# One layer with two gated linear mixers and routed expert lookup

A Trainium2 kernel in Tile, and a series of changes to it. Each change is traced through the code, then its result is given.

The kernel projects eight prompt tiles and one sample tile, keeps the results in DRAM scratch, and runs two recurrent mixers tile by tile. `out_proj` and `route` then score the product keys of each group of tiles, and `select` picks 16 experts per head on VectorE and ScalarE. The tiles in `DENSE` multiply by all 128 blocks of experts under a gate matrix, with operands split into high and low F32R parts; the other tiles fetch rows of `u` and `v` by indirect DMA from GpSimd. Generators interleaved by `weave` set the order of the code, and the slots of each tag together with tracked dependencies order the engines. The pool `dv` takes over the bytes of `rt` and `gx` after `rctx.close()`, with `reuse_waits="tile"`.

## The inputs

The reference program's inputs, by name, type and shape:

~~~text
x_prompt: float32 [1, 1024, 1024]
x_sample: float32 [1, 32, 1024]
state_gla: float32 [1, 1, 4, 64, 128]
state_gdn: float32 [1, 1, 4, 128, 128]
state_gdn_conv: float32 [1, 1, 3, 1536]
norm_mix_w: float32 [1, 1024]
w_in: float32 [1, 1024, 3608]
gla_w_gk2: float32 [1, 16, 256]
gla_b_gk: float32 [1, 256]
gla_norm_w: float32 [1, 128]
gdn_conv_w: float32 [1, 4, 1536]
gdn_a_log: float32 [1, 4]
gdn_dt_bias: float32 [1, 4]
gdn_norm_w: float32 [1, 128]
w_out: float32 [1, 1024, 1024]
norm_ffn_w: float32 [1, 1024]
peer_wq: float32 [1, 1024, 2048]
peer_k1: float32 [1, 8, 128, 128]
peer_k2: float32 [1, 8, 128, 128]
peer_u: float32 [1, 16384, 1024]
peer_v: float32 [1, 16384, 1024]
norm_final_w: float32 [1024]
~~~

## The kernel

This version passes the check below. Parts that the changes do not touch are left out, as marked.

~~~python
from contextlib import ExitStack, nullcontext
from itertools import chain
import numpy as np
import concourse.bass as bass
import concourse.tile as tile
from concourse import mybir
from concourse._compat import with_exitstack
from concourse.masks import make_identity
F32 = mybir.dt.float32
F32R = mybir.dt.float32r
I32 = mybir.dt.int32
U8 = mybir.dt.uint8
U16 = mybir.dt.uint16
BF16 = mybir.dt.bfloat16
AF = mybir.ActivationFunctionType
ALU = mybir.AluOpType
AX = mybir.AxisListType
P = 128
D = 1024
KB = D // P
SEQ = 1024
DEC = 32
NT = SEQ // P
EPS = 1e-6
NEG = -3.0e38
TOPK = 16
NCAND = 50
LENS = [16, 8, 5, 4, 3, 2, 2, 2]
OFFS = [0, 16, 24, 29, 33, 36, 38, 40, 42, 43, 44, 45, 46, 47, 48, 49]
PROJ = [[0, 1, "S"], [2, 3, 4], [5, 6, 7]]
GROUPS = [[0], [1, "S"], [2, 3], [4, 5], [6, 7]]
DENSE = [2, 3, 4, 5]
CB = 4
OB = 2
SB = {"s_w2k_128": 9, "s_w1k_256": 4, "s_w1k_64": 6, "s_qh": 2}
COMING = {1: [0, 1], 2: [2, 3]}
CP = 2
BGN = [0, 0, 14, 14, 14, 14, 14, 14, 14]
GORD = [2, 3, 4, 5]
GN = 2
WB = 2
UB = 3
VB = 5
NG = NT + 1 - len(DENSE)
WDB = 3
EARLY = [0, 1, "S"]
SP0 = 2
W2 = 10
TM = 4
GT = 32
def bc(ap, shape):
    return ap.to_broadcast(shape)
@with_exitstack
def layer_kernel(ctx: ExitStack, tc: tile.TileContext, A: dict):
    nc = tc.nc
    mm = nc.tensor.matmul
    const = ctx.enter_context(tc.tile_pool(name="const", bufs=1))
    dram = ctx.enter_context(tc.tile_pool(name="dram", bufs=1, space=bass.MemoryType.DRAM))
    psum = ctx.enter_context(tc.tile_pool(name="psum", bufs=1, space=bass.MemoryType.PSUM))
    gs = ctx.enter_context(tc.tile_pool(name="gs", bufs=1, side="right"))
    rctx = ExitStack()
    rt = rctx.enter_context(tc.tile_pool(name="rt", bufs=1))
    mctx = ExitStack()
    mc = mctx.enter_context(tc.tile_pool(name="mc", bufs=1))
    mx = mctx.enter_context(tc.tile_pool(name="mx", bufs=1))
    nbank = [0]
    def bank(name, stream=None):
        if stream is None:
            nbank[0] += 1
            stream = ("rt", "gla", "rt", "gla", "gdA", "gdB")[nbank[0] % 6]
        return psum.tile([P, 512], F32, name=name, tag=stream, bufs=1 if stream in ("gdA", "gdB") else 2)
    def mixer_tables():
        tc.keep_in_program_order(nc.scalar.preload_act_table_set("natural_log_exp_and_others"))
    mixer_tables()
    ident = const.tile([P, P], F32, name="ident")
    make_identity(nc, ident)
    ones = const.tile([P, P], F32, name="ones")
    nc.gpsimd.memset(ones, 1.0)
    eps = const.tile([P, 1], F32, name="eps")
    nc.vector.memset(eps, EPS)
    tri = mc.tile([P, P], F32, name="tri")
    nc.gpsimd.memset(tri, 1.0)
    nc.gpsimd.affine_select(out=tri, in_=tri, pattern=[[1, P]], base=0, channel_multiplier=-1,
                            compare_op=ALU.is_ge, fill=0.0)
    stc = mc.tile([P, P], F32, name="stc")
    nc.gpsimd.memset(stc, 1.0)
    nc.gpsimd.affine_select(out=stc, in_=stc, pattern=[[-1, P]], base=-1, channel_multiplier=1,
                            compare_op=ALU.is_ge, fill=0.0)
    iota128 = const.tile([P, P], F32, name="iota128")
    nc.gpsimd.iota(iota128, pattern=[[1, P]], base=0, channel_multiplier=0,
                   allow_small_or_imprecise_dtypes=True)
    offs = const.tile([P, 15], F32, name="offs")
    for q in range(15):
        nc.gpsimd.memset(offs[:, q:q + 1], float(OFFS[q + 1]))
    noffs = const.tile([P, 15], F32, name="noffs")
    nc.vector.tensor_scalar(noffs, offs, -1.0, 1.0, op0=ALU.mult, op1=ALU.add)
    def row_bcast(name, src, n, pool):
        t = pool.tile([P, n], F32, name=name)
        nc.sync.dma_start(t, bass.AP(tensor=src.tensor, offset=src.offset, ap=[[0, P], [1, n]]))
        return t
    def ntok(t):
        return DEC if t == "S" else P
    xres, h2d, xdram = {}, {}, {}
    MD = sum(ntok(t) for t in DENSE)
    dcol = {t: i * P for i, t in enumerate(DENSE)}
    h2Td = dram.tile([P, KB, MD], F32, name="h2Td")
    where, d_sm, d_qk, d_cv, d_tm = {}, [], [], [], []
    for g, ts in enumerate(PROJ):
        for i, t in enumerate(ts):
            where[t] = g, i
        n = i * P + ntok(t)
        d_sm.append(dram.tile([64, n], F32, name=f"d_sm{g}"))
        d_qk.append(dram.tile([P, 4, n], F32, name=f"d_qk{g}"))
        d_cv.append(dram.tile([P, 12, n], F32, name=f"d_cv{g}"))
        d_tm.append(dram.tile([3, n, 512], F32, name=f"d_tm{g}"))
    gd = dram.tile([P, P // CB, MD // GT, CB * GT], F32, name="gd")
    def rms_scale(x, n, pool):
        ss = pool.tile([P, 1], F32, name="rs_ss", bufs=3)
        if pool.name == "rt":
            junk = rt.tile([P, D], BF16, name="rs_junk", tag="T")
        elif pool.name == "dv":
            junk = dn.tile([P, D], BF16, name="rs_junk", tag="w", bufs=3)
        else:
            junk = gp.tile([P, D], F32, name="rs_junk", tag="vg", bufs=VB)
        nc.scalar.activation(junk[:n], x, AF.Square, accum_out=ss[:n])
        return inverse_rms(ss, n, pool)
    def inverse_rms(ss, n, pool):
        r = pool.tile([P, 1], F32, name="rs_r", bufs=3)
        nc.scalar.activation(r[:n], ss[:n], AF.Ln, bias=eps[:n], scale=1.0 / D)
        nc.scalar.activation(r[:n], r[:n], AF.Exp, scale=-0.5)
        return r
    def transpose_rows(dst, off, src, n, halves=(0, 1), stream=None):
        for half in halves:
            p = bank("ptr", stream)
            for j in range(4):
                b = (half * 4 + j if len(halves) == 2 else j) * P
                nc.tensor.transpose(p[:, j * P:j * P + n], src[:n, b:b + P],
                                    ident[:n, :n])
            nc.scalar.copy(dst[:, half * 4:half * 4 + 4, off:off + n],
                           p.rearrange("p (j t) -> p j t", j=4)[:, :, :n])
    def col(t):
        return SEQ if t == "S" else t * P
    def split(hi, lo, x):
        nc.scalar.copy(hi, x)
        nc.vector.tensor_tensor(lo, x, hi.bitcast(F32), op=ALU.subtract)
        return hi, lo
    def mm3(out, a, b, first, last, **kw):
        mm(out, a[0], b[0], start=first, stop=False, **kw)
        mm(out, a[1], b[0], start=False, stop=False, **kw)
        mm(out, a[0], b[1], start=False, stop=last, **kw)
    aA, egA, nrA = [], [], []
    for g, ts in enumerate(PROJ):
        aA.append(mc.tile([P, len(ts), 4], F32, name=f"aA{g}"))
        egA.append(mc.tile([P, len(ts), 12], F32, name=f"egA{g}"))
        nrA.append(mc.tile([P, len(ts), 20], F32, name=f"nrA{g}"))
    def pieces(g):
        ts = PROJ[g]
        nf = sum(t != "S" for t in ts)
        return [(0, nf, P)] + [(nf, nf + 1, DEC)] * (nf < len(ts))
    def frame_gates(g, p1, smT, dtb, nexa):
        ni = len(PROJ[g])
        a, eg = aA[g], egA[g]
        sm = p1.tile([P, ni, 8], F32, name="sm")
# ... lines 164 to 172 left out
        x = p1.tile(S3, F32, name="gx")
        nc.vector.tensor_tensor(x, sm[:, :, 0:4], bc(dtb[:, None, :], S3), op=ALU.add)
        e = p1.tile(S3, F32, name="ge")
        nc.vector.scalar_tensor_tensor(e, x, -1.0, x, op0=ALU.mult, op1=ALU.min)
        nc.scalar.activation(e, e, AF.Exp)
        ib = p1.tile(S3, F32, name="ib")
# ... lines 179 to 192 left out
    def frame_norms(g, p1, ss, ib):
# ... lines 194 to 197 left out
        ln = p1.tile([P, ni, 8], F32, name="lnn")
# ... lines 199 to 207 left out
    def project(g):
        tiles = PROJ[g]
        ni = len(tiles)
        N = (ni - 1) * P + ntok(tiles[-1])
# ... lines 212 to 215 left out
        def pbank(name):
            turn[0] += 1
            return bank(name, streams[turn[0] % len(streams)])
        xin = []
        for t in tiles:
            x = rt.tile([P, D], F32, name="x", tag="xr", bufs=2)
            nc.sync.dma_start(x[:ntok(t)], A["xs"] if t == "S" else A["xp"][t * P:(t + 1) * P, :])
            xin.append(x)
            if t == tiles[0]:
                nmix = rt.tile([P, D], F32, name="nmix", tag="wqb", bufs=4)
                nc.sync.dma_start(nmix, bass.AP(tensor=A["nmix"].tensor, offset=A["nmix"].offset, ap=[[0, P], [1, D]]))
        hh = p1.tile([P, KB, 3 * P], F32R, name="hh")
        hl = p1.tile([P, KB, 3 * P], F32R, name="hl")
        def chunk(src):
            w = rt.tile(list(src.shape), F32, name="w", tag="wqb", bufs=4)
            nc.sync.dma_start(w, src)
            wh = p1.tile(list(src.shape), F32R, name="wh", tag="wh", bufs=WB)
            wl = p1.tile(list(src.shape), F32R, name="wl", tag="wl", bufs=WB)
            return split(wh, wl, w)
        for i, t in enumerate(tiles):
            n, x = ntok(t), xin[i]
            ss = p1.tile([P, 1], F32, name="ss", bufs=2)
            junk = rt.tile([P, D], BF16, name="rs_junk", tag="T")
# ... lines 239 to 251 left out
        def by_channel(src):
            p = pbank("pcm")
            for kh in range(2):
                w = chunk(src[kh])
                for a, b in ((w[0], hh), (w[0], hl), (w[1], hh)):
                    for k in range(4):
                        mm(p[:, :N], a[:, k], b[:, kh * 4 + k, :N], start=b is hh and a is w[0] and kh + k == 0,
                           stop=a is w[1] and kh * 4 + k == KB - 1)
            return p
        def row_tile():
            return p1.tile([P, 3 * P], F32, name="row", bufs=2)
        if first:
            cw = pk["cw"] = p1.tile([P, 12, 4], F32, name="cw")
            nc.sync.dma_start(cw, A["convw"])
            pk["gw"] = p1.tile([P, 2, P], F32, name="gw")
# ... lines 267 to 269 left out
            pk["hist"] = p1.tile([P, 12, 3], F32, name="hist")
            nc.vector.memset(pk["hist"], 0.0)
            pk["tails"] = p1.tile([P, 12, 3], F32, name="tails")
# ... lines 273 to 284 left out
        ss = p1.tile([P, ni, 8], F32, name="ssn")
# ... lines 286 to 288 left out
        def norms():
            b, sq = sqs.pop(0)
            pn = bank("pn", "rt")
            for i, t in enumerate(tiles):
                n, o = ntok(t), i * P + (3 if t == "S" else 0)
                mm(pn[:n, i:i + 1], sq[:, o:o + n], ones[:, 0:1], start=True, stop=True)
            for i0, i1, n in pieces(g):
                nc.scalar.copy(ss[:n, i0:i1, b], pn[:n, i0:i1])
            if b == 7:
                frame_norms(g, p1, ss, ib)
        for u in range(16):
# ... lines 300 to 310 left out
            L = N + 3 if sample else N
            ci = p1.tile([P, 3 * P + 3], F32, name="ci", bufs=1)
# ... lines 313 to 326 left out
            if b < 8:
                sq = p1.tile([P, 3 * P], F32, name="sq", bufs=1)
# ... lines 329 to 334 left out
        for u in range(6):
# ... lines 336 to 350 left out
            for i, t in enumerate(tiles):
                n = ntok(t)
                o = p1.tile([P, 256], F32, name="o", bufs=OB)
# ... lines 354 to 368 left out
    def inputs(t):
        n = ntok(t)
        g, c0 = where[t][0], where[t][1] * P
        sml = mtile(t, [64, n], "sml", bufs=2)
        nc.sync.dma_start(sml, d_sm[g][:, c0:c0 + n])
        nc.vector.memset(sml[32:33], 1.0)
        qk = mtile(t, [P, 4, n], "qk", bufs=2)
        nc.sync.dma_start(qk, d_qk[g][:, :, c0:c0 + n])
        cv = mtile(t, [P, 12, n], "cv", bufs=2)
        nc.sync.dma_start(cv, d_cv[g][:, :, c0:c0 + n])
        mixT[t] = rt.tile([P, KB, n], F32, name="mixT", tag="mixS" if t == "S" else "mixT", bufs=1 if t == "S" else 3)
        return gdn_free(t, cv), gla(t, qk, sml[:33])
    def by_token(t, c):
        n = ntok(t)
        g, c0 = where[t][0], where[t][1] * P
        x = mx.tile([P, 512], F32, name=f"tm{c}", tag="tm", bufs=TM)
        nc.sync.dma_start(x[:n], d_tm[g][c, c0:c0 + n, :])
        return x
    def mtile(t, shape, name, tag=None, bufs=1):
        if t != "S":
            return mx.tile(shape, F32, name=name, tag=tag or name, bufs=bufs)
        tag = "s_" + (f"{tag}_{int(np.prod(shape[1:]))}" if tag in ("w1k", "w2k") else name)
        return sp.tile(shape, F32, name=name, tag=tag, bufs=SB.get(tag, 1))
    def out_proj(tiles):
        for t in tiles:
            xres[t] = rt.tile([P, D], F32, name="xr", bufs=2)
            nc.sync.dma_start(xres[t][:ntok(t)], A["xs"] if t == "S" else A["xp"][t * P:(t + 1) * P, :])
        for half in range(8):
            w = rt.tile([P, KB, P], F32, name="wch", tag="wqb", bufs=4)
# ... lines 398 to 406 left out
        for t in tiles:
            n = ntok(t)
            xdram[t] = dram.tile([n, D], F32, name=f"xd_{t}")
            nc.sync.dma_start(xdram[t], xres[t][:n])
    def route(tiles):
        offs = {}
        N = 0
# ... lines 414 to 416 left out
        h2T = rt.tile([P, KB, N], F32, name="h2T", bufs=1)
        nffn = rt.tile([P, D], F32, name="nffn", tag="wqb", bufs=4)
        nc.sync.dma_start(nffn, bass.AP(tensor=A["nffn"].tensor, offset=A["nffn"].offset, ap=[[0, P], [1, D]]))
        for t in tiles:
# ... lines 421 to 427 left out
            else:
                h2d[t] = dram.tile([n, D], F32, name=f"h2d_{t}")
                nc.sync.dma_start(h2d[t], h2[:n])
        vt = {t: rt.tile([P, 16, 16], F32, name="vt", bufs=2) for t in tiles}
        it = {t: rt.tile([P, 16, 16], U16, name="it", bufs=2) for t in tiles}
        for b in range(16):
            w = rt.tile([P, KB + 1, P], F32, name="wqb", tag="wqb", bufs=4)
# ... lines 435 to 438 left out
            qb = rt.tile([P, N], F32, name="qb", bufs=2)
# ... lines 440 to 444 left out
            for i, t in enumerate(tiles):
                n = ntok(t)
                sc = rt.tile([P, P], F32, name="sc", bufs=2)
                nc.scalar.copy(sc[:n], ps[:n, i * P:(i + 1) * P])
                sc2 = rt.tile([P, P], F32, name="sc2", bufs=2)
# ... lines 450 to 460 left out
    def routing(tiles):
        yield from out_proj(tiles)
        yield from route(tiles)
    def gla(t, qk, glrT):
# ... lines 465 to 467 left out
        if t == "S":
            S = mtile(t, [P, 2, P], "s1_S", tag="w1k", bufs=8)
            nc.sync.dma_start(S, A["sgla"].rearrange("(c two) d e -> (two d) c e", two=2))
        else:
            S = S1["P"]
# ... lines 473 to 484 left out
        G = mtile(t, [P, 2, n], "G", tag="w1k", bufs=8)
# ... lines 486 to 501 left out
        for lv in range(-1, n.bit_length() - 1):
            if lv < 0:
                qh, kh = qk[:, 0:2], qk[:, 2:4]
            else:
                s = 1 << lv
                E = mtile(t, [P, 2, n], "E", tag="w1k", bufs=8)
# ... lines 508 to 541 left out
        mix = head_norm(n, oh, None, g1, sp.tile([P, 512], F32, name="s_mix") if t == "S" else None)
# ... lines 543 to 554 left out
    def head_norm(n, o, rq, gate, mix=None):
        which = "A" if rq is None else "B"
        if mix is None:
            mix = mx.tile([P, 512], F32, name="mix")
        ss = mx.tile([P, 4], F32, name="hn_ss" + which, bufs=1)
        junk = mx.tile([P, P], F32, name="hn_junk" + which)
# ... lines 561 to 573 left out
    def gdn_free(t, cv):
# ... lines 575 to 592 left out
        LT = mtile(t, [P, 4, n], "LT", tag="w2k", bufs=W2)
# ... lines 594 to 600 left out
        QK = mtile(t, [P, 4, n], "QK", tag="w2k", bufs=W2)
        nc.vector.tensor_tensor(QK[:n], pq[:n, :4 * n].rearrange("p (h t) -> p h t", h=4), dec[:n], op=ALU.mult)
        def v3(p):
            return p[:n, :4 * n].rearrange("p (h t) -> p h t", h=4)
        X = mtile(t, [P, 4, n], "X", tag="w2k", bufs=W2)
        XT = mtile(t, [P, 4, n], "XT", tag="w2k", bufs=W2)
        idb = bc(ident[:n, None, :n], [n, 4, n])
        nlv = n.bit_length() - 1
        for lv in range(nlv):
            if lv == 0:
                ML = mtile(t, [P, 4, n], "ML", tag="w2k", bufs=W2)
# ... lines 612 to 624 left out
            nc.vector.tensor_tensor(T1[:n], v3(p1), bc(lmt[:n, lv, None, :n], [n, 4, n]), op=ALU.mult)
            def blk(x, half):
                return x.rearrange("p (b x) -> p b x", x=2 * s)[:, :, half * s:(half + 1) * s]
            def upd(x, p, half):
                xv = x[:n].rearrange("p h (b x) -> p (h b) x", x=2 * s)[:, :, half * s:(half + 1) * s]
                nc.vector.tensor_tensor(xv, xv, p[:n, :2 * n].rearrange("p (c x) -> p c x", x=s), op=ALU.subtract)
# ... lines 631 to 644 left out
    def gdn_state(t):
        n = ntok(t)
        if t == "S":
            S = mx.tile([P, 4, P], F32, name="s2_S", tag="w2k", bufs=W2)
            nc.sync.dma_start(S, A["sgdn"].rearrange("h d e -> d h e"))
        else:
            S = S2["P"]
# ... lines 652 to 658 left out
        kt = mx.tile(H4, F32, name="kt", tag="w2k", bufs=W2)
# ... lines 660 to 664 left out
        vy = mx.tile(H4, F32, name="vy", tag="w2k", bufs=W2)
# ... lines 666 to 679 left out
        z = mx.tile(H4, F32, name="z", tag="w2k", bufs=W2)
        nc.vector.tensor_tensor(z[:n], py[:n].rearrange("p (h d) -> p h d", h=4), bc(nbr2[:n, :, None], [n, 4, P]),
                                op=ALU.mult)
        zd = mx.tile(H4, F32, name="zd", tag="w2k", bufs=W2)
# ... lines 684 to 688 left out
        o = mx.tile([P, 512], F32, name="od", tag="w2k", bufs=W2)
# ... lines 690 to 708 left out
        yield None
        transpose_rows(mixT[t], 0, o, n, halves=[1], stream="gdB")
    def select(t, vt, it, h0=0, h1=8):
        n, H = ntok(t), h1 - h0
        hs = slice(h0, h1)
        v4 = vt.rearrange("p (h two) k -> p h two k", two=2)[:n, hs]
        i4 = it.rearrange("p (h two) k -> p h two k", two=2)[:n, hs]
        ca = rt.tile([P, 8, NCAND], F32, name="ca")
        for q in range(8):
            ln, of = LENS[q], OFFS[q]
            nc.vector.tensor_tensor(ca[:n, :H, of:of + ln], bc(v4[:, :, 0, q:q + 1], [n, H, ln]),
                                    v4[:, :, 1, 0:ln], op=ALU.add)
        nc.vector.tensor_tensor(ca[:n, :H, 42:50], v4[:, :, 0, 8:16], bc(v4[:, :, 1, 0:1], [n, H, 8]), op=ALU.add)
        scv = rt.tile([P, 8, 16], F32, name="scv")
        pos = rt.tile([P, 8, 16], U16, name="pos")
        yield None
        for h in range(H):
            ca2 = rt.tile([P, NCAND], F32, name="ca2", bufs=2)
            nc.vector.max(scv[:n, h, 0:8], ca[:n, h, :])
            nc.vector.max_index(pos[:n, h, 0:8], scv[:n, h, 0:8], ca[:n, h, :])
            nc.vector.match_replace(ca2[:n], scv[:n, h, 0:8], ca[:n, h, :], NEG)
            nc.vector.max(scv[:n, h, 8:16], ca2[:n])
            nc.vector.max_index(pos[:n, h, 8:16], scv[:n, h, 8:16], ca2[:n])
            if h % 2:
                yield None
        sc = scv[:n, :H]
        posf = rt.tile([P, 8, 16], F32, name="posf")[:n, :H]
        nc.vector.tensor_copy(posf, pos[:n, :H])
        S3 = [n, H, 16]
        M = rt.tile([P, 15, P], U8, name="M")[:n, :, :H * 16]
        for q in range(15):
            nc.scalar.activation(M[:, q, :], posf.rearrange("p h k -> p (h k)"), AF.Relu, bias=noffs[:n, q:q + 1])
        M4 = M.rearrange("p q (h k) -> p q h k", h=H)
        yield None
        if h0 == 0:
            pool = rt if t in DENSE else gs
            picked[t] = [rt.tile([P, P], U16, name="i1", bufs=len(DENSE)), rt.tile([P, P], U16, name="i2", bufs=len(DENSE)),
                         pool.tile([P, P], F32, name="gate", bufs=len(DENSE) if t in DENSE else NG)]
        i1, i2, g3 = [x.rearrange("p (h k) -> p h k", h=8)[:n, hs] for x in picked[t][:3]]
        nc.scalar.copy(i1, bc(i4[:, :, 0, 0:1], S3))
        base = rt.tile([P, 8, 16], F32, name="base")[:n, :H]
        nc.vector.memset(base, 0.0)
        for q in range(1, 16):
            nc.vector.copy_predicated(i1, M4[:, q - 1], bc(i4[:, :, 0, q:q + 1], S3))
            if q < 8:
                nc.vector.copy_predicated(base, M4[:, q - 1], bc(offs[:n, q - 1:q, None], S3))
            if q % 4 == 0:
                yield None
        nc.vector.tensor_tensor(base, posf, base, op=ALU.subtract)
        q2 = rt.tile([P, 8, 16], U16, name="q2")[:n, :H]
        nc.vector.scalar_tensor_tensor(q2, posf, float(OFFS[8]), base, op0=ALU.is_lt, op1=ALU.mult)
        T = rt.tile([P, 8, 16, 8], U16, name="T")[:n, :H]
        nc.scalar.copy(T, bc(i4[:, :, 1, None, 0:8], [n, H, 16, 8]))
        for w in (8, 4, 2, 1):
            bit = rt.tile([P, 8, 16], U16, name="bit", bufs=2)[:n, :H]
            nc.vector.tensor_scalar(bit, q2, w, None, op0=ALU.bitwise_and)
            nc.vector.copy_predicated(T[:, :, :, 0:w], bc(bit[:, :, :, None], [n, H, 16, w]),
                                      bc(i4[:, :, 1, None, 8:16], [n, H, 16, 8]) if w == 8 else T[:, :, :, w:2 * w])
        nc.scalar.copy(i2, T[:, :, :, 0])
        if t not in DENSE:
            row_numbers(t, hs)
        yield None
        nc.vector.tensor_tensor(g3, sc, bc(sc[:, :, 0:1], S3), op=ALU.subtract)
        nc.scalar.activation(g3, g3, AF.Exp)
        gsum = rt.tile([P, 8], F32, name="gsum")[:n, :H]
# ... lines 774 to 777 left out
        if h1 == 8:
            sel[t] = picked[t] if t in DENSE else prepare_rows(t)
    def selecting(wait=False):
        while chosen or (wait and running[0]):
            if chosen:
                yield from select(*chosen.pop(0))
            else:
                yield None
    def mark_end():
        running[0] = False
        yield None
    def gate_matrix(t):
        i1, i2, gate = sel[t]
        n = ntok(t)
        ff = gx.tile([P, 2, P], F32, name="ff")
        nc.scalar.copy(ff[:n, 0, :], i1[:n])
        nc.scalar.copy(ff[:n, 1, :], i2[:n])
        p = bank("pgt", "gla")
        for i, x in enumerate((ff[:n, 0, :], ff[:n, 1, :], gate[:n])):
            nc.tensor.transpose(p[:, i * n:(i + 1) * n], x, ident[:n, :n])
        fw = gx.tile([P, 3, P], F32, name="gmf")
        nc.scalar.copy(fw[:, :, :n], p[:, :3 * n].rearrange("p (a t) -> p a t", a=3))
        f1, f2, gT = [fw[:, i, :] for i in range(3)]
        for ch in range(n // GT):
            st = gx.tile([P, P, GT], F32, name="gst", bufs=2)
            for q in range(GT // 4):
                t0 = ch * GT + q * 4
                Aq = gx.tile([P, 4, P], F32, name="gA", tag="gab", bufs=6)
                Bq = gx.tile([P, 4, P], F32, name="gB", tag="gab", bufs=6)
                nc.vector.tensor_tensor(Bq, bc(iota128[:, None, :], [P, 4, P]), bc(f2[:, t0:t0 + 4, None], [P, 4, P]),
                                        op=ALU.is_equal)
                nc.vector.tensor_tensor(Aq, bc(iota128[:, None, :], [P, 4, P]), bc(f1[:, t0:t0 + 4, None], [P, 4, P]),
                                        op=ALU.is_equal)
                for j in range(4):
                    nc.scalar.activation(Aq[:, j, :], Aq[:, j, :], AF.Copy, scale=gT[:, t0 + j:t0 + j + 1])
                pm = bank("pgm", ("gla", "gdA", "gla", "gdB")[q % 4])
                for j in range(4):
                    mm(pm[:, j * P:(j + 1) * P], Aq[:, j, :], Bq[:, j, :], start=True, stop=True)
                nc.scalar.copy(st[:, :, q * 4:q * 4 + 4].rearrange("p i t -> p t i"),
                               pm.rearrange("p (t i) -> p t i", t=4))
                yield None
            nc.sync.dma_start(gd[:, :, dcol[t] // GT + ch, :], st.rearrange("p (g c) t -> p g (c t)", c=CB))
    def dense_in():
        M = MD
        hl = dn.tile([P, KB, M], F32R, name="hl")
        hh = dn.tile([P, KB, M], F32R, name="hh")
        hp = []
        for kb in range(KB):
            hx = dn.tile([P, M], F32, name="hx", tag="w", bufs=3)
            nc.sync.dma_start(hx, h2Td[:, kb, :])
            hp.append(split(hh[:, kb, :], hl[:, kb, :], hx))
        return hp
    def dense(hp):
        M = MD
        vrows = A["v"].rearrange("(a b) d -> b a d", b=P)
        for j in range(P // CB):
            G = dv.tile([P, M // GT, CB, GT], F32, name="G", bufs=2)
            if j > 0:
                nc.sync.dma_start(G, gd[:, j].rearrange("p c (b f) -> p c b f", b=CB))
            ws, vs = [], []
            for b in range(CB):
                blk = j * CB + b
                ux = dv.tile([P, KB, P], F32, name="ux", tag="vx", bufs=4)
                (nc.scalar if blk < 1 else nc.sync).dma_start(ux, A["ut"][blk])
                uh = dv.tile([P, KB, P], F32R, name="uh", bufs=2)
                ul = dv.tile([P, KB, P], F32R, name="ul", bufs=2)
                with tc.high_priority() if blk < 1 else nullcontext():
                    u = split(uh, ul, ux)
                w = dn.tile([P, M], F32, name="w", bufs=3)
                pD = bank("pD", "rt")
                for kb in range(KB):
                    mm3(pD, (u[0][:, kb, :], u[1][:, kb, :]), hp[kb], kb == 0, kb == KB - 1)
                nc.scalar.activation(w, pD, AF.Gelu_apprx_tanh)
                if blk == P - 1:
                    mixer_tables()
                if j == 0 and b == 0:
                    nc.sync.dma_start(G, gd[:, j].rearrange("p c (b f) -> p c b f", b=CB))
                w3 = w.rearrange("p (c f) -> p c f", f=GT)
                nc.vector.tensor_tensor(w3, w3, G[:, :, b, :], op=ALU.mult)
                wh = dv.tile([P, M], F32R, name="wh", bufs=CB)
                wl = dv.tile([P, M], F32R, name="wl", bufs=CB)
                ws.append(split(wh, wl, w))
                vx = dv.tile([P, D], F32, name="vx", tag="vx", bufs=4)
                nc.sync.dma_start(vx, vrows[blk])
                vh = dv.tile([P, D], F32R, name="vh", bufs=CB)
                vl = dv.tile([P, D], F32R, name="vl", bufs=CB)
                vs.append(split(vh, vl, vx))
            if j == 0:
                acc = [dv.tile([P, D], F32, name=f"acc{t}") for t in DENSE]
                for t, a in zip(DENSE, acc):
                    nc.sync.dma_start(a, xdram[t])
            for ti in range(len(DENSE)):
                for half in range(2):
                    p = bank("pV", ("gla", ("gdA", "gdB")[ti % 2])[half])
                    cs = slice(half * 512, (half + 1) * 512)
                    ts_ = slice(ti * P, (ti + 1) * P)
                    for b in range(CB):
                        mm3(p, [x[:, ts_] for x in ws[b]], [x[:, cs] for x in vs[b]], b == 0, b == CB - 1)
                    nc.vector.tensor_tensor(acc[ti][:, cs], acc[ti][:, cs], p, op=ALU.add)
        nf = dv.tile([P, D], F32, name="nfD", tag="vx", bufs=4)
        load_nfin(nf)
        for t, a in zip(DENSE, acc):
            final_norm(a, dv, nf)
            nc.sync.dma_start(A["yp"][t * P:(t + 1) * P, :], a)
    def load_nfin(dst):
        nc.sync.dma_start(dst, bass.AP(tensor=A["nfin"].tensor, offset=A["nfin"].offset, ap=[[0, P], [1, D]]))
    def final_norm(x, pool, nf):
        r = rms_scale(x, P, pool)
        nc.vector.scalar_tensor_tensor(x, x, r, nf, op0=ALU.mult, op1=ALU.mult)
    def idx_of(ap):
        return bass.IndirectOffsetOnAxis(ap=ap, axis=0)
    def row_numbers(t, hs):
        if hs.start == 0:
            picked[t] += [rt.tile([P, P], F32, name="ef"), gs.tile([P, P], I32, name="ei", bufs=NG)]
        i1, i2, _, ef, ei = [x[:ntok(t), hs.start * 16:hs.stop * 16] for x in picked[t]]
        nc.vector.scalar_tensor_tensor(ef, i1, 128.0, i2, op0=ALU.mult, op1=ALU.add)
        nc.vector.tensor_copy(ei, ef)
    def prepare_rows(t):
        _, _, gate, ef, ei = picked[t]
        n = ntok(t)
        eiT = gs.tile([P, P], I32, name="eiT", bufs=NG)
        pe = bank("pe", "rt")
        nc.tensor.transpose(pe[:, :n], ef[:n], ident[:n, :n])
        nc.vector.tensor_copy(eiT[:, :n], pe[:, :n])
        if t == "S":
            ei, gate = spread(ei, "eiS", I32), spread(gate, "gateS", F32)
        return ei, eiT, gate
    def spread(x, name, dtype):
        y = gs.tile([P, DEC], dtype, name=name)
        for c in range(4):
            nc.sync.dma_start(y[c * DEC:(c + 1) * DEC], x[:DEC, c * DEC:(c + 1) * DEC])
        return y
    def u_phase(t, ei, eiT, gate):
        act = gs.tile([P, P], F32, name="act", bufs=2)
        h2 = ge.tile([P, D], F32, name="h2", bufs=1)
        slots = DEC if t == "S" else P
        if t == "S":
            for c in range(4):
                nc.sync.dma_start(h2[c * DEC:(c + 1) * DEC], h2d[t])
        else:
            nc.sync.dma_start(h2, h2d[t])
        yield None
        for k in range(slots):
            e = t == 0 or k % 4 < 3
            g = (ge if e else gp).tile([P, D], F32, name="ug", bufs=UB if e else 1)
            nc.gpsimd.indirect_dma_start(out=g, out_offset=None, in_=A["u"], in_offset=idx_of(ei[:, k:k + 1]))
            nc.vector.scalar_tensor_tensor(g, g, 1.0, h2, op0=ALU.mult, op1=ALU.mult,
                                           accum_out=act[:, k:k + 1])
            yield None
        with tc.high_priority():
            nc.scalar.activation(act[:, :slots], act[:, :slots], AF.Gelu_apprx_tanh)
            if t in EARLY:
                mixer_tables()
            nc.vector.tensor_tensor(act[:, :slots], act[:, :slots], gate[:, :slots], op=ALU.mult)
            wT = gs.tile([P, P], F32, name="wT", bufs=2)
            pw = bank("pw", "pv")
            if t == "S":
                for c in range(4):
                    cs = slice(c * DEC, (c + 1) * DEC)
                    mm(pw[cs, :DEC], act[:, :DEC], ident[:, cs], start=True, stop=True, tile_position=(0, c * DEC))
            else:
                nc.tensor.transpose(pw[:, :P], act, ident)
            nc.scalar.copy(wT[:, :ntok(t)], pw[:, :ntok(t)])
        ready[t] = eiT, wT
    def v_phase(t, more):
        eiT, wT = ready[t]
        pv = [bank("pv0", "pv"), bank("pv1", "pv")]
        ns = ntok(t) // 4
        W4 = wT[:, :ntok(t)].rearrange("p (c r) -> p c r", c=4)
        for r in range(ns):
            wd = gp.tile([P, 4, 32], F32, name="wd", bufs=WDB)
            nc.vector.scalar_tensor_tensor(wd, bc(iota128[:, None, :32], [P, 4, 32]), float(r),
                                           bc(W4[:, :, r:r + 1], [P, 4, 32]), op0=ALU.is_equal, op1=ALU.mult)
            vs = []
            for c in range(4):
                tok = c * ns + r
                own = (r * 4 + c) % (VB + UB + 1)
                if more and own >= VB:
                    g = (ge if own < VB + UB else gp).tile([P, D], F32, name="ug", bufs=UB if own < VB + UB else 1)
                else:
                    g = gp.tile([P, D], F32, name="vg", bufs=VB)
                nc.gpsimd.indirect_dma_start(out=g, out_offset=None, in_=A["v"],
# ... lines 960 to 962 left out
            def product(half, c):
                return mm(pv[half][c * 32:(c + 1) * 32, :], wd[:, c, :], vs[c][:, half * 512:(half + 1) * 512],
                          start=(r == 0), stop=(r == ns - 1), tile_position=(0, c * 32), skip_group_check=True)
            with tc.issue_after(product(0, 3).ins):
                for half in range(2):
                    for c in range(3 + half):
                        product(half, c)
        x = gp.tile([P, D], F32, name="xf", tag="vg", bufs=VB)
# ... lines 971 to 979 left out
        nf = gp.tile([P, D], F32, name="nf", tag="vg", bufs=VB)
        load_nfin(nf)
        final_norm(x, gp, nf)
        if t == "S":
            for c in range(4):
# ... lines 985 to 987 left out
    def urgent(gen):
        while True:
            with tc.high_priority():
                if next(gen, 0) == 0:
                    return
            yield None
    def some(gen, n, pace=1):
        while n is None or n > 0:
            for _ in range(pace):
                if next(gen, 0) == 0:
                    return
            n = n and n - 1
            yield None
    def values(t, more):
        return urgent(v_phase(t, more))
    def weave(*gens):
        gens = [g for g in gens if g is not None]
        while gens:
            for g in list(gens):
                if next(g, 0) == 0:
                    gens.remove(g)
    ready = {}
    p1ctx = ExitStack()
    p1 = p1ctx.enter_context(tc.tile_pool(name="p1", bufs=1))
    spctx = ExitStack()
    sp = spctx.enter_context(tc.tile_pool(name="sp", bufs=1, side="right"))
    weave(project(0))
    lmt = mc.tile([P, 7, P], BF16, name="lmt")
    lm0 = mc.tile([P, P], F32, name="lm0")
    lmw = mc.tile([P, P], F32, name="lmw", tag="eps2")
    lmu = mc.tile([P, 8, P], U8, name="lmu")
    nc.gpsimd.memset(lmt, 1.0)
    for i in range(7):
# ... lines 1021 to 1024 left out
        for dst, pats in ((lm, (([[-2 * s, nb], [0, 2], [0, s]], 0, 1),
# ... lines 1026 to 1030 left out
            v = dst.rearrange("p (n h s) -> p n h s", n=nb, h=2)
            for pat, base, cm in pats:
                nc.gpsimd.affine_select(out=v, in_=v, pattern=pat, base=base, channel_multiplier=cm,
                                        compare_op=ALU.is_ge, fill=0.0)
        nc.vector.tensor_copy(lmu[:, i, :], lm)
    nc.vector.tensor_copy(lmu[:, 7, :], ident)
    gk2 = mc.tile([33, 256], F32, name="gk2")
# ... lines 1038 to 1041 left out
    S1["P"] = mc.tile([P, 2, P], F32, name="s1_P")
    S2["P"] = mc.tile([P, 4, P], F32, name="s2_P")
    nc.gpsimd.memset(S1["P"], 0.0)
    nc.gpsimd.memset(S2["P"], 0.0)
    sel, picked, mixT = {}, {}, {}
    gdn_pending = {}
    behind, chosen = iter(()), []
    coming = {k: project(g) for g, ks in COMING.items() for k in ks[:1]}
    for g, ks in COMING.items():
        for k in ks[1:]:
            coming[k] = coming[ks[0]]
    for k in range(NT + 1):
        parts = [selecting(), some(behind, BGN[k])]
        if k in coming:
            last = coming[k] is not coming.get(k + 1)
            parts.append(some(coming[k], None if last else 13, 1 if not last else CP))
        if k:
            parts.append(gdn_state(k - 1) if k != 2 else chain(gdn_state(1), gdn_state("S")))
        if k == 0:
            free_s, gla_s = inputs("S")
        if k < NT:
            parts += inputs(k)
        if k < 2:
            parts.append((free_s, gla_s)[k])
        weave(*parts)
        if k == 2:
            spctx.close()
            ge = ctx.enter_context(tc.tile_pool(name="ge", bufs=1, side="right", reuse_waits="tile"))
        if k in coming and last and k + 1 not in coming:
            p1ctx.close()
            gp = ctx.enter_context(tc.tile_pool(name="gp", bufs=1, side="right", reuse_waits="tile"))
        for g in GROUPS:
            if k and max(t for t in g if t != "S") == k - 1:
                if g is GROUPS[0]:
                    with tc.high_priority():
                        weave(routing(g))
                        weave(selecting())
                else:
                    behind = chain(behind, routing(g))
    nc.sync.dma_start(A["o_gla_p"].rearrange("(c two) d e -> (two d) c e", two=2), S1["P"])
    nc.sync.dma_start(A["o_gdn_p"].rearrange("h d e -> d h e"), S2["P"])
    mctx.close()
    gx = rctx.enter_context(tc.tile_pool(name="gx", bufs=1, reuse_waits="tile"))
    dn = ctx.enter_context(tc.tile_pool(name="dn", bufs=1, side="right", reuse_waits="tile"))
    running = [True]
    gms = chain(*(gate_matrix(t) for t in GORD[:GN]))
    weave(selecting(True), chain(behind, mark_end()), gms)
    weave(selecting(), chain(gms, *(gate_matrix(t) for t in GORD[GN:])))
    hp = dense_in()
    rctx.close()
    dv = ctx.enter_context(tc.tile_pool(name="dv", bufs=1, reuse_waits="tile"))
    dense(hp)
    prev = None
    for t in [t for g in GROUPS for t in g if t not in DENSE]:
        weave(values(prev, False) if prev is not None else None, u_phase(t, *sel[t]))
        prev = t
    weave(values(prev, True))
OUTS = dict(yp=(SEQ, D), ys=(DEC, D), o_gla_p=(4, 64, 128), o_gdn_p=(4, 128, 128), o_conv_p=(128, 12, 3),
            o_gla_s=(4, 64, 128), o_gdn_s=(4, 128, 128), o_conv_s=(128, 12, 3))
def prepare(x_prompt, x_sample, state_gla, state_gdn, state_gdn_conv, norm_mix_w, w_in, gla_w_gk2, gla_b_gk,
# ... lines 1102 to 1106 left out
    def rows(m):
        return m.reshape(KB, P, m.shape[1]).transpose(1, 0, 2)
    wc = np.concatenate([gq, gk, dqkv, gv, gg, dz], 1)
    wsm = np.zeros((D, P), w.dtype)
    wsm[:, 0:16], wsm[:, 36:40], wsm[:, 40:44] = glr, da, db
    def parts(m, k):
        return rows(m).reshape(P, KB // k, k, m.shape[1]).transpose(1, 0, 2, 3)
    win_c = np.stack([parts(wc[:, i:i + P], 4) for i in range(0, 2048, P)])
    win_t = np.stack([parts(wc[:, i:i + 256], 2) for i in range(2048, 3584, 256)])
# ... lines 1116 to 1119 left out
    return dict(
# ... lines 1121 to 1129 left out
        wq=np.stack([np.concatenate([rows(wqm[:, b * P:(b + 1) * P]), k12[:, b:b + 1]], 1) for b in range(16)]),
        ut=np.asarray(peer_u)[0].reshape(P, P, KB, P).transpose(1, 3, 2, 0),
        u=np.asarray(peer_u)[0], v=np.asarray(peer_v)[0])
def kernel(**inputs):
# ... lines 1134 to 1137 left out
    for name, a in prepare(**inputs).items():
        a = np.ascontiguousarray(a)
        arrays[name] = a
        A[name] = nc.dram_tensor(name, a.shape, mybir.dt.from_np(a.dtype), kind="ExternalInput").ap()
    for name, shape in OUTS.items():
        A[name] = nc.dram_tensor(name, shape, F32, kind="ExternalOutput").ap()
    with tile.TileContext(nc, schedule_with_timeline_sim=True) as tc:
        layer_kernel(tc, A)
    r = run_bass_kernel_spmd(nc, [arrays], core_ids=[0]).results[0]
    def conv(a):
        return np.ascontiguousarray(a.transpose(2, 1, 0)).reshape(1, 1, 3, 1536)
# ... lines 1149 to 1151 left out
~~~

## The check

Each version is built for the chip and then run in the instruction-level simulator with its race detector on. The run must end, and the outputs must be finite and agree with the reference within bounds. A version can fail by a data race (a PSUM bank conflict among them), a semaphore race, a deadlock, NaN or inf, wrong values, a read of memory that it has not written, or a refusal by the build. The simulator fills memory that was never written with NaN and refuses most reads of bytes that still belong to an earlier tile. Tile gives a tile its slot at its first write; tiles of one tag take their slots in the order in which the code first writes them, while other ready work may be reordered; a deadlock over slots is found when the kernel is built.

## Change 1, to the kernel above

~~~diff
--- before.py
+++ after.py
@@ -35,6 +35,7 @@
 SB = {"s_w2k_128": 9, "s_w1k_256": 4, "s_w1k_64": 6, "s_qh": 2}
 COMING = {1: [0, 1], 2: [2, 3]}
 CP = 2
+AHEAD = 2
 BGN = [0, 0, 14, 14, 14, 14, 14, 14, 14]
 GORD = [2, 3, 4, 5]
 GN = 2
@@ -60,6 +61,13 @@
     gs = ctx.enter_context(tc.tile_pool(name="gs", bufs=1, side="right"))
     rctx = ExitStack()
     rt = rctx.enter_context(tc.tile_pool(name="rt", bufs=1))
+    for w, dt, tag, bufs in ((D, F32, "xr", 2), (KB * P + P, F32, "wqb", 4), (KB * DEC, F32, "mixS", 1),
+                             (KB * P, F32, "mixT", 3), (KB * 2 * P, F32, "h2T", 1), (2 * P, F32, "qb", 2),
+                             (D, BF16, "T", 1), (256, F32, "vt", 2), (256, U16, "it", 2), (8 * NCAND, F32, "ca", 1),
+                             (P, F32, "scv", 1), (P, U16, "pos", 1), (NCAND, F32, "ca2", 2), (P, F32, "posf", 1),
+                             (15 * P, U8, "M", 1), (P, U16, "i1", len(DENSE)), (P, U16, "i2", len(DENSE)),
+                             (P, F32, "base", 1), (P, U16, "q2", 1), (P, U16, "bit", 2), (P, F32, "ef", 1)):
+        rt.tile([P, w], dt, name=tag, tag=tag, bufs=bufs)
     mctx = ExitStack()
     mc = mctx.enter_context(tc.tile_pool(name="mc", bufs=1))
     mx = mctx.enter_context(tc.tile_pool(name="mx", bufs=1))
@@ -778,8 +786,10 @@
         if h1 == 8:
             sel[t] = picked[t] if t in DENSE else prepare_rows(t)
     def selecting(wait=False):
-        while chosen or (wait and running[0]):
-            if chosen:
+        def ahead():
+            return chosen and chosen[0][0] not in GROUPS[-1]
+        while ahead() or (wait and running[0]):
+            if ahead():
                 yield from select(*chosen.pop(0))
             else:
                 yield None
@@ -829,6 +839,7 @@
         return hp
     def dense(hp):
         M = MD
+        acc = []
         vrows = A["v"].rearrange("(a b) d -> b a d", b=P)
         for j in range(P // CB):
             G = dv.tile([P, M // GT, CB, GT], F32, name="G", bufs=2)
@@ -841,13 +852,16 @@
                 (nc.scalar if blk < 1 else nc.sync).dma_start(ux, A["ut"][blk])
                 uh = dv.tile([P, KB, P], F32R, name="uh", bufs=2)
                 ul = dv.tile([P, KB, P], F32R, name="ul", bufs=2)
-                with tc.high_priority() if blk < 1 else nullcontext():
+                if blk == 0:
+                    acc += [dv.tile([P, D], F32, name=f"acc{t}") for t in DENSE]
+                with tc.high_priority() if blk < AHEAD else nullcontext():
                     u = split(uh, ul, ux)
                 w = dn.tile([P, M], F32, name="w", bufs=3)
                 pD = bank("pD", "rt")
-                for kb in range(KB):
-                    mm3(pD, (u[0][:, kb, :], u[1][:, kb, :]), hp[kb], kb == 0, kb == KB - 1)
-                nc.scalar.activation(w, pD, AF.Gelu_apprx_tanh)
+                with tc.high_priority() if blk < AHEAD else nullcontext():
+                    for kb in range(KB):
+                        mm3(pD, (u[0][:, kb, :], u[1][:, kb, :]), hp[kb], kb == 0, kb == KB - 1)
+                    nc.scalar.activation(w, pD, AF.Gelu_apprx_tanh)
                 if blk == P - 1:
                     mixer_tables()
                 if j == 0 and b == 0:
@@ -863,7 +877,6 @@
                 vl = dv.tile([P, D], F32R, name="vl", bufs=CB)
                 vs.append(split(vh, vl, vx))
             if j == 0:
-                acc = [dv.tile([P, D], F32, name=f"acc{t}") for t in DENSE]
                 for t, a in zip(DENSE, acc):
                     nc.sync.dma_start(a, xdram[t])
             for ti in range(len(DENSE)):
@@ -1086,8 +1099,9 @@
     running = [True]
     gms = chain(*(gate_matrix(t) for t in GORD[:GN]))
     weave(selecting(True), chain(behind, mark_end()), gms)
-    weave(selecting(), chain(gms, *(gate_matrix(t) for t in GORD[GN:])))
+    weave(chain(gms, *(gate_matrix(t) for t in GORD[GN:])))
     hp = dense_in()
+    weave(chain(*(select(*c) for c in chosen)))
     rctx.close()
     dv = ctx.enter_context(tc.tile_pool(name="dv", bufs=1, reuse_waits="tile"))
     dense(hp)
~~~

The change names the `rt` tags up front, holds the `select` calls of `GROUPS[-1]` until after `dense_in`, declares `acc` earlier and raises the priority of the first `AHEAD` blocks of `dense`. Two things are to be checked: whether the unwritten `rt.tile` calls leave every slot of their tags free, and whether the held-back `select` calls finish with their `rt` tiles before `dv` tiles take those bytes.

The loop calls `rt.tile([P, w], dt, name=tag, tag=tag, bufs=bufs)` for 21 tags and drops each result, so no instruction writes these tiles. A slot is taken at the first write, and here there is none. The counts equal those at the real calls: 4 for `wqb`, 2 for `ca2`, 1 for `ca`. Every slot stays free.

Routing is chained in the order of `GROUPS`, so after the first `weave` only calls for tiles 6 and 7 remain in `chosen`, and `sel[4]` and `sel[5]` are set. By the end of the second `weave` the gate matrices have read all four dense `i1` and `i2` tiles, which frees those slots. `chain` ends one `select` before the next starts, so each access to `ca`, `ca2` or `base` by the first call precedes the second call's first write.

Both calls precede `rctx.close()`, and a `dv` tile waits for the `rt` tiles under it. Raised priority only chooses among ready work. `pe` precedes `pD` in the PSUM tag "rt", and no `select` instruction needs anything from `dense`, so the waits end.

Verdict: it passes the check.

Result: the version passed the check.

## Change 2, on top of change 1

~~~diff
--- before.py
+++ after.py
@@ -35,7 +35,7 @@
 SB = {"s_w2k_128": 9, "s_w1k_256": 4, "s_w1k_64": 6, "s_qh": 2}
 COMING = {1: [0, 1], 2: [2, 3]}
 CP = 2
-AHEAD = 2
+AHEAD = 1
 BGN = [0, 0, 14, 14, 14, 14, 14, 14, 14]
 GORD = [2, 3, 4, 5]
 GN = 2
@@ -849,7 +849,8 @@
             for b in range(CB):
                 blk = j * CB + b
                 ux = dv.tile([P, KB, P], F32, name="ux", tag="vx", bufs=4)
-                (nc.scalar if blk < 1 else nc.sync).dma_start(ux, A["ut"][blk])
+                with tc.high_priority() if blk < AHEAD else nullcontext():
+                    (nc.scalar if blk < 1 else nc.sync).dma_start(ux, A["ut"][blk])
                 uh = dv.tile([P, KB, P], F32R, name="uh", bufs=2)
                 ul = dv.tile([P, KB, P], F32R, name="ul", bufs=2)
                 if blk == 0:
~~~

The change sets `AHEAD` to 1 and puts the load of block 0's `ux`, issued on `nc.scalar`, under raised priority. Two things are to be checked: whether that load still waits for the last access to the `rt` bytes under `ux` without blocking the work that frees them, and whether block 1, now at normal priority, gets its `uh`, `ul` and `pD` slots in order.

Block 0's `ux` is a `dv` tile, and `dv` opens after `rctx.close()` with `reuse_waits="tile"`. Its load depends on every access to the `rt` and `gx` tiles under it, whichever these are; all of them are earlier in the code, the gate matrices and the chained `select` calls included, and none reads anything that `dense` writes. The Trainium skill's page "DMA: Bandwidth & Descriptors" says that a DMA's semaphore wait is held on the issuing sequencer, so a load queued before ScalarE work that it needs would stall that work. An instruction is ordered only after those it depends on, however high its priority. Any ScalarE work that leads to the release therefore already stands ahead of the load on that queue.

For block 1, `blk < AHEAD` is now false. `uh` and `ul` have 2 slots, for blocks 0 and 1 in code order. `pD` takes the PSUM tag "rt" with 2 banks, behind `pe`. Tag "vx" has 4 slots, filled by `ux`, `vx`, `ux`, `vx` of these two blocks. Block 1 needs nothing from block 2, so normal priority moves its time and not its place in these tags.

Verdict: it passes the check.

Result: the version passed the check.

## Change 3, to the kernel above

This one passes the check and is taken as given; some later changes start from it.

~~~diff
--- before.py
+++ after.py
@@ -29,21 +29,21 @@
 OFFS = [0, 16, 24, 29, 33, 36, 38, 40, 42, 43, 44, 45, 46, 47, 48, 49]
 PROJ = [[0, 1, "S"], [2, 3, 4], [5, 6, 7]]
 GROUPS = [[0], [1, "S"], [2, 3], [4, 5], [6, 7]]
-DENSE = [2, 3, 4, 5]
+DENSE = [3, 4, 5, 6]
 CB = 4
 OB = 2
 SB = {"s_w2k_128": 9, "s_w1k_256": 4, "s_w1k_64": 6, "s_qh": 2}
 COMING = {1: [0, 1], 2: [2, 3]}
 CP = 2
 BGN = [0, 0, 14, 14, 14, 14, 14, 14, 14]
-GORD = [2, 3, 4, 5]
+GORD = [3, 4, 5, 6]
 GN = 2
 WB = 2
 UB = 3
 VB = 5
 NG = NT + 1 - len(DENSE)
 WDB = 3
-EARLY = [0, 1, "S"]
+EARLY = [0, 1, "S", 2]
 SP0 = 2
 W2 = 10
 TM = 4
@@ -951,9 +951,8 @@
             vs = []
             for c in range(4):
                 tok = c * ns + r
-                own = (r * 4 + c) % (VB + UB + 1)
-                if more and own >= VB:
-                    g = (ge if own < VB + UB else gp).tile([P, D], F32, name="ug", bufs=UB if own < VB + UB else 1)
+                if more and (r % 2 or c % 2):
+                    g = ge.tile([P, D], F32, name="ug", bufs=UB) if c < 3 else gp.tile([P, D], F32, name="ug", bufs=1)
                 else:
                     g = gp.tile([P, D], F32, name="vg", bufs=VB)
                 nc.gpsimd.indirect_dma_start(out=g, out_offset=None, in_=A["v"],
~~~

## Change 4, on top of change 3

~~~diff
--- before.py
+++ after.py
@@ -951,8 +951,9 @@
             vs = []
             for c in range(4):
                 tok = c * ns + r
-                if more and (r % 2 or c % 2):
-                    g = ge.tile([P, D], F32, name="ug", bufs=UB) if c < 3 else gp.tile([P, D], F32, name="ug", bufs=1)
+                own = (r * 4 + c) % (VB + UB + 1)
+                if more and own >= VB:
+                    g = (ge if own < VB + UB else gp).tile([P, D], F32, name="ug", bufs=UB if own < VB + UB else 1)
                 else:
                     g = gp.tile([P, D], F32, name="vg", bufs=VB)
                 nc.gpsimd.indirect_dma_start(out=g, out_offset=None, in_=A["v"],
~~~

The change makes `v_phase` pick gather buffers by a rotation over `VB + UB + 1` positions instead of by the parity of `r` and `c`. Two things are to be checked: whether any four consecutive positions can be live together in the slots of `vg` and the two `ug` tags, and whether every earlier `u_phase` tile in `ug` is released before `v_phase` gathers into its slot.

With `more` true, `own = (r * 4 + c) % (VB + UB + 1)` runs through 5 + 3 + 1 = 9 positions. Positions 0 to 4 take `vg` with 5 slots, 5 to 7 take `ug` of `ge` with 3, and 8 takes `ug` of `gp` with 1. The four tiles of one `r` stay live until the products of that `r` have read `vs`. Four consecutive positions differ modulo 9, so no tag is asked for more tiles than it has slots. A position returns after nine gathers, so from the tenth gather on, a slot is held up only by products of round `r - 2` or `r - 3`, and those need no later gather; the first nine gathers follow tiles of earlier phases.

`more` is true only in `weave(values(prev, True))`, after `u_phase` of tile 7 has been driven to its end. That phase makes 128 `ug` tiles, 96 in `ge` and 32 in `gp`. Each is gathered and then read by one `scalar_tensor_tensor`, its last access. All of them precede the new gathers within their tags, so the raised priority of `urgent` cannot overtake them, and none waits for this `v_phase`. Each slot is therefore released before the new gather writes it.

Verdict: it passes the check.

Result: the version passed the check.

## Change 5, on top of change 1

~~~diff
--- before.py
+++ after.py
@@ -61,13 +61,6 @@
     gs = ctx.enter_context(tc.tile_pool(name="gs", bufs=1, side="right"))
     rctx = ExitStack()
     rt = rctx.enter_context(tc.tile_pool(name="rt", bufs=1))
-    for w, dt, tag, bufs in ((D, F32, "xr", 2), (KB * P + P, F32, "wqb", 4), (KB * DEC, F32, "mixS", 1),
-                             (KB * P, F32, "mixT", 3), (KB * 2 * P, F32, "h2T", 1), (2 * P, F32, "qb", 2),
-                             (D, BF16, "T", 1), (256, F32, "vt", 2), (256, U16, "it", 2), (8 * NCAND, F32, "ca", 1),
-                             (P, F32, "scv", 1), (P, U16, "pos", 1), (NCAND, F32, "ca2", 2), (P, F32, "posf", 1),
-                             (15 * P, U8, "M", 1), (P, U16, "i1", len(DENSE)), (P, U16, "i2", len(DENSE)),
-                             (P, F32, "base", 1), (P, U16, "q2", 1), (P, U16, "bit", 2), (P, F32, "ef", 1)):
-        rt.tile([P, w], dt, name=tag, tag=tag, bufs=bufs)
     mctx = ExitStack()
     mc = mctx.enter_context(tc.tile_pool(name="mc", bufs=1))
     mx = mctx.enter_context(tc.tile_pool(name="mx", bufs=1))
~~~

The change removes the opening loop that names the `rt` tags with their sizes and `bufs`, so the calls that use the tiles set them. Two things are to be checked: whether each `rt` tag still gets room for its largest tile and the same `bufs`, and whether the raised-priority blocks of `dense` wait for the held-back `select` calls wherever `dv` now overlies their `rt` tiles.

Slots of a tag are sized to the largest tile that uses it, whichever call comes first. `wqb` starts with `nmix` of 1024 floats and still gets 1152 from `[P, KB + 1, P]`; every call says `bufs=4`. `T` serves `rs_junk`, 1024 BF16, and the U16 tile of 8 * 16 * 8, both 2048 bytes. `ca`, `scv`, `base` and `ef` name no count and take the pool's 1, while `ca2`, `bit`, `vt` and `it` say 2 and `i1` and `i2` say `len(DENSE)`. Room and counts equal those of the removed loop; only the order in which tags appear differs, and their place in `rt` may differ with it.

A `dv` tile waits for whichever `rt` tiles lie under its bytes, since `dv` has `reuse_waits="tile"`, so the wait follows the new layout. The held-back calls run through `chain` before `rctx.close()`: the first finishes with the single `ca`, `base` and `T` before the second writes them. They need nothing from `dense`, and their `pe` banks precede `pD` in the PSUM tag "rt". Blocks 0 and 1 are raised, yet a write to one of their `dv` tiles becomes ready only after the `rt` tiles under it are released.

Verdict: it passes the check.

Result: the version passed the check.

## Change 6, on top of change 3

~~~diff
--- before.py
+++ after.py
@@ -889,7 +889,7 @@
     def row_numbers(t, hs):
         if hs.start == 0:
             picked[t] += [rt.tile([P, P], F32, name="ef"), gs.tile([P, P], I32, name="ei", bufs=NG)]
-        i1, i2, _, ef, ei = [x[:ntok(t), hs.start * 16:hs.stop * 16] for x in picked[t]]
+        i1, i2, _, ef, ei = [x[:, hs.start * 16:hs.stop * 16] for x in picked[t]]
         nc.vector.scalar_tensor_tensor(ef, i1, 128.0, i2, op0=ALU.mult, op1=ALU.add)
         nc.vector.tensor_copy(ei, ef)
     def prepare_rows(t):
~~~

The change makes `row_numbers` work on all `P` partitions of `i1`, `i2`, `ef` and `ei` instead of the first `ntok(t)`. Two things are to be checked: whether every partition of `i1` and `i2` that it reads has been written for each `t`, including "S", and whether `prepare_rows` and `spread` use only those rows of `ef` and `ei` that belong to tokens.

`select` calls `row_numbers` for each tile outside `DENSE`: 0, 1, "S", 2 and 7. It takes `i1` and `i2` through `[:n, hs]` with `n = ntok(t)`, and `nc.scalar.copy(i1, ...)`, the `copy_predicated` calls on `i1` and `nc.scalar.copy(i2, T[:, :, :, 0])` all write through that view. For a prompt tile n is 128, so the new slice names the same rows as the old one. For "S" n is `DEC` = 32, and partitions 32 to 127 of its two tiles have no writer.

`nc.vector.scalar_tensor_tensor(ef, i1, 128.0, i2, ...)` now reads 128 partitions, 96 of them unwritten in these tiles. A slot used before would not help, because bytes of an earlier tile are refused as well. `i1` is the first input, so the read breaks there; `i2` has the same hole.

At the second place, `prepare_rows` transposes `ef[:n]` and `spread` copies `x[:DEC, ...]`, so only the 32 token rows are used. A chip would compute surplus rows that nothing reads; what is broken is the simulator's rule on unwritten memory.

Verdict: it reads memory that it has not written, or goes out of bounds.

Result: the version read memory that it had not written, or went out of bounds.

~~~text
RuntimeError: Attempt to read data for sbuf tensor i1_10149 (id: 1505) accessed memory that's partially uninitialized
~~~
